# A change to a kernel

A Trainium2 kernel in Tile. Each change is traced through the code before it is run; then its result is given, and at the end why.

## The inputs

From the reference program:

~~~python
D_MODEL = 1024
BATCH = 1
SEQ = 1024
DEPTH = 2
N_A_LAYERS = DEPTH // 2
N_B_LAYERS = DEPTH - N_A_LAYERS
CONV_WIDTH = D_MODEL
CONV_KERNEL = 31
N_HEADS = D_MODEL // 128
HEAD_DIM = 64
V_DIM = 2 * HEAD_DIM
ATTN_WIDTH = N_HEADS * V_DIM
Q_BLOCK = 128
EPS = 1e-6
kernel_name = "yoco_conformer_diffattn_hybrid"
_drawn_inputs = setup_inputs
def setup_inputs(seed: int = 0) -> dict:
    key = jax.random.key(seed)
    ks = jax.random.split(key, 20)
    D, E, K = D_MODEL, CONV_WIDTH, CONV_KERNEL
    nA, nB = N_A_LAYERS, N_B_LAYERS
    nrm = lambda k, shape, fan: jax.random.normal(k, shape, jnp.float32) * fan ** -0.5
    gain = lambda k, shape: 1.0 + 0.02 * jax.random.normal(k, shape, jnp.float32)
    kv_cols = 2 * N_HEADS * HEAD_DIM + ATTN_WIDTH
    q_cols = 2 * N_HEADS * HEAD_DIM + ATTN_WIDTH
    return {
        "x": jax.random.normal(ks[0], (BATCH, SEQ, D), jnp.float32),
        "a_g_pre": gain(ks[1], (nA, D)),
        "a_w_in": nrm(ks[2], (nA, D, 3 * E), D),
        "a_w_dw": nrm(ks[3], (nA, K, E), K),
        "a_b_dw": 0.02 * jax.random.normal(ks[4], (nA, E), jnp.float32),
        "a_ln_g": gain(ks[5], (nA, E)),
        "a_ln_b": 0.02 * jax.random.normal(ks[6], (nA, E), jnp.float32),
        "a_w_out": nrm(ks[7], (nA, E, D), E),
        "a_g_post": gain(ks[8], (nA, D)),
        "kv_g": gain(ks[9], (D,)),
        "w_kv": nrm(ks[10], (D, kv_cols), D),
        "b_g_pre": gain(ks[11], (nB, D)),
        "b_w_in": nrm(ks[12], (nB, D, q_cols), D),
        "b_lambda": 0.1 * jax.random.normal(ks[13], (nB, 4, HEAD_DIM), jnp.float32),
        "b_g_sub": gain(ks[14], (nB, V_DIM)),
        "b_w_out": nrm(ks[15], (nB, ATTN_WIDTH, D), ATTN_WIDTH),
        "b_g_post": gain(ks[16], (nB, D)),
    }
def setup_inputs(seed=0):
    import zlib
    import numpy as np
    out = dict(_drawn_inputs(seed))
    spreads = {}
    factors = {'a_g_post': 2.894,
     'kv_g': 3.344,
     'b_g_pre': 3.347,
     'b_lambda': 5.146,
     'b_g_sub': 4.995,
     'b_g_post': 4.947}
    for name, (base, spread) in spreads.items():
        noise = np.random.default_rng([zlib.crc32(name.encode()), seed]).standard_normal(out[name].shape)
        drawn = base * np.exp(spread * noise) if base else spread * noise
        out[name] = __import__('jax').numpy.asarray(drawn.astype(out[name].dtype))
    for name, factor in factors.items():
        out[name] = (out[name] * factor).astype(out[name].dtype)
    return out
~~~

## The kernel

This version passes the check below. Parts that the changes do not touch are left out, as marked.

~~~python
import math
from contextlib import ExitStack
import concourse.bass as bass
import concourse.tile as tile
from concourse import mybir
from concourse.masks import make_identity
from concourse._compat import with_exitstack
F32 = mybir.dt.float32
F32R = mybir.dt.float32r
I32 = mybir.dt.int32
AF = mybir.ActivationFunctionType
ALU = mybir.AluOpType
AX = mybir.AxisListType
PSUM = bass.MemoryType.PSUM
DRAM = bass.MemoryType.DRAM
P = 128
S = 1024
D = 1024
# ... lines 19 to 35 stand in the diff
    def __init__(self, shape, tag=None, phys=None):
        self.shape, self.tag, self.phys = list(shape), tag, phys
        self.lane = None
        self.hist, self.ops, self.left, self.ends = [], set(), 0, {}
    def __getitem__(self, idx):
        idx = idx if isinstance(idx, tuple) else (idx,)
        box = []
        for i, n in enumerate(self.shape):
            s = idx[i] if i < len(idx) else slice(None)
            if isinstance(s, int):
                box.append((s, s + 1))
            else:
                box.append((s.start or 0, n if s.stop is None else s.stop))
        return View(self, box, [lambda ap: ap[idx]],
                    not all(isinstance(s, slice) for s in idx))
    def all(self):
        return self[tuple(slice(None) for _ in self.shape)]
    def ap(self):
        if self.phys is not None:
            return self.phys
        n = math.prod(self.shape[1:])
        ap = self.tag.phys[self.slot][:, :n]
        if len(self.shape) > 2:
            names = "abcde"[: len(self.shape) - 1]
            ap = ap.rearrange(f"p ({' '.join(names)}) -> p {' '.join(names)}",
                              **dict(zip(names, self.shape[1:])))
        return ap
class View:
    def __init__(self, buf, box, steps, _=False):
        self.buf, self.box, self.steps = buf, box, steps
    def _then(self, fn):
        return View(self.buf, self.box, self.steps + [fn])
    def rearrange(self, pat, **kw):
        return self._then(lambda ap: ap.rearrange(pat, **kw))
    def bitcast(self, dt):
        return self._then(lambda ap: ap.bitcast(dt))
# ... lines 72 to 85 left out
    def __init__(self, name, width, bufs, epoch, dtype=F32, space=None):
        self.name, self.width, self.bufs, self.epoch = name, width, bufs, epoch
        self.dtype, self.space = dtype, space
        self.count, self.next = {}, {}
        self.slots = [({}, i) for i in range(bufs)]
        self.phys = None
# ... lines 92 to 102 left out
TUNE = dict(LOOK=0.14, BG=31502, FS=45301, FS0=1201, CS=86770, EV=157158, WT=0.609, CV0=46679,
# ... lines 104 to 176 left out
class Plan:
    def __init__(self, nc):
        self.nc, self.ops, self.tags, self.shift = nc, [], {}, 0
        self.lane, self.gate, self.floor, self.early, self.label = "A", None, 0, False, ""
    def tag(self, name, width, bufs, epoch=None, dtype=F32, space=None):
        self.tags[name] = Tag(name, width, bufs, epoch, dtype, space)
    def tile(self, tag, *shape, lane=None):
        t = self.tags[tag]
        b = Buf([P, *shape], tag=t)
        b.lane = lane or self.lane
        assert math.prod(shape) <= t.width, (tag, shape)
        return b
    def op(self, alts, fn, reads, writes, nbytes=0, gate=None):
        o = Op()
        o.seq = len(self.ops)
        o.shift, o.floor, o.label = self.shift, self.floor, self.label
        o.alts, o.fn, o.args, o.bytes = alts, fn, (reads, writes), nbytes
        o.early = self.early
        o.deps, o.users, o.allocs, o.bufs, o.table, o.soft, o.cols = set(), [], [], set(), None, set(), 128
        if gate is not None:
            o.deps.add(gate)
        for w, views in ((False, reads), (True, writes)):
            for v in views:
                if not isinstance(v, View):
                    continue
                b = v.buf
                if b.tag is not None and not b.ops:
                    assert w, "read before write"
                    b.order = b.tag.count.get(b.lane, 0)
                    b.tag.count[b.lane] = b.order + 1
                    b.first = o
                    o.allocs.append(b)
                elif b.tag is not None and b.first is not o:
                    o.soft.add(b.first)
                b.ops.add(o)
                o.bufs.add(b)
                keep = []
                for box, p, pw in b.hist:
                    if p is not o and (w or pw) and all(
                            x0 < y1 and y0 < x1 for (x0, x1), (y0, y1) in zip(box, v.box)):
                        o.deps.add(p)
                        if w and all(y0 <= x0 and x1 <= y1
                                     for (x0, x1), (y0, y1) in zip(box, v.box)):
                            continue
                    keep.append((box, p, pw))
                keep.append((v.box, o, w))
                b.hist = keep
        self.ops.append(o)
        return o
    def schedule(self):
# ... lines 227 to 229 left out
        dma = 0.0
# ... lines 231 to 247 left out
        left = {}
# ... lines 249 to 283 left out
        done, order = 0, []
        while done < len(self.ops):
            best = None
            for e in engines:
# ... lines 288 to 309 left out
                if pick is not None:
# ... lines 311 to 314 left out
                    if rush:
                        s, _, pick = min(rush, key=lambda x: x[:2])
# ... lines 317 to 338 left out
            if e == "SP":
                dma = max(s + cost + 650.0, dma) + o.bytes / 360.0
# ... lines 341 to 370 left out
    def emit(self, tc, outer):
# ... lines 372 to 377 left out
        def open_pools(epoch, stack):
            for space in (None, PSUM):
                ts = [t for t in self.tags.values() if t.epoch == epoch and t.space == space]
# ... lines 381 to 385 left out
                for t in ts:
                    t.phys = [pool.tile([P, t.width], t.dtype, name=f"{t.name}_{i}")
# ... lines 388 to 409 left out
    def mm(self, out, pairs, start, stop, cost, gate=None, cols=None):
        k = len(pairs)
        def fn(e, r, w):
            for i in range(k):
                e.matmul(w[0], lhsT=r[2 * i], rhs=r[2 * i + 1], start=start and i == 0,
                         stop=stop and i == k - 1)
        flat = [x for p in pairs for x in p]
        cols = cols or sum(math.prod(b - a for a, b in (y.box if isinstance(y, View) else ((0, P), (0, 1)))[1:])
                   for _, y in pairs)
        out = View(out.buf, out.buf.all().box, out.steps)
        o = self.op([("PE", cost)], fn, flat, [out], 0, gate)
        o.cols = cols * (1 if cost < 400 * k or cols < 200 else 4)
        return o
    def act(self, out, src, func, scale=1.0, bias=0.0, accum=None, psum=False):
        aps = [x for x in (scale, bias) if not isinstance(x, float)]
        cost = 0.833 * out.n + (51 if psum else 93) + 93 * len(aps) + (93 if accum else 0)
        def fn(e, r, w):
            kw = {}
            rest = r[1:]
            kw["scale"] = scale if isinstance(scale, float) else rest.pop(0)
            if not (isinstance(bias, float) and bias == 0.0):
                kw["bias"] = bias if isinstance(bias, float) else rest.pop(0)
            if accum is not None:
                kw["accum_out"] = w[1]
            e.activation(w[0], r[0], func, **kw)
        o = self.op([("ACT", cost)], fn, [src, *aps], [out] + ([accum] if accum else []))
        o.table = {AF.Exp: "exp", AF.Silu: "silu"}.get(func)
        return o
    def copy(self, out, src, psum=False, engines=("ACT",)):
        n = out.n
        cost = {"ACT": 0.833 * n + (51 if psum else 93),
                "DVE": n / (0.96 if psum else 1.92) + 69}
        def fn(e, r, w):
            (e.copy if hasattr(e, "activation") else e.tensor_copy)(w[0], r[0])
        return self.op([(e, cost[e]) for e in engines], fn, [src], [out])
    def tt(self, out, a, b, alu, engines=("DVE",), pool=2.1):
        n = out.n
        cost = {"DVE": n / 0.96 + 69, "POOL": pool * n + 150}
        return self.op([(e, cost[e]) for e in engines],
                lambda e, r, w: e.tensor_tensor(w[0], r[0], r[1], alu), [a, b], [out])
    def ts(self, out, a, s1, s2, o1, o2, fast=False):
        cost = out.n / (1.92 if fast else 0.96) + 69
        sc = [s for s in (s1, s2) if s is not None and not isinstance(s, (int, float))]
        def fn(e, r, w):
            rest = r[1:]
            v = [x if x is None or isinstance(x, (int, float)) else rest.pop(0)
                 for x in (s1, s2)]
            if o2 is None:
                e.tensor_scalar(w[0], r[0], v[0], None, o1)
            else:
                e.tensor_scalar(w[0], r[0], v[0], v[1], o1, o2)
        return self.op([("DVE", cost + 60 * len(sc))], fn, [a, *sc], [out])
    def stt(self, out, a, s, b, o1, o2):
        imm = isinstance(s, float)
        def fn(e, r, w):
            e.scalar_tensor_tensor(w[0], r[0], s if imm else r[2], r[1], o1, o2)
        return self.op([("DVE", out.n / 0.96 + (69 if imm else 129))], fn,
                [a, b] + ([] if imm else [s]), [out])
    def dma(self, out, src, nbytes, gate=None):
# ... lines 469 to 475 stand in the diff
    R = Plan(nc)
    x1_d = Buf([2, P, NT, TH], phys=dr.tile([2, P, NT, TH], F32, name="x1_d"))
# ... lines 478 to 485 stand in the diff
    ones_r = cst.tile([P, P], F32R, name="ones_r")
    nc.vector.tensor_copy(ones_r, ident)
    make_identity(nc, ident)
    warm = cst.tile([P, 1], F32, name="warm")
    nc.vector.memset(warm, 0.0)
    nc.scalar.activation(warm, warm, AF.Exp)
    col_d = cst.tile([P, 1], F32, name="col_d")
    nc.gpsimd.memset(col_d, 1.0 / D)
    col_e = cst.tile([P, 1], F32, name="col_e")
    nc.gpsimd.memset(col_e, 1.0 / P)
    pr = cst.tile([P, C_END], F32, name="pr")
    pr = Buf([P, C_END], phys=pr)
    rn = [Buf([P, TH], phys=cst.tile([P, TH], F32, name=f"rn{t}")) for t in range(2)]
    rt = [Buf([P, 4], phys=cst.tile([P, 4], F32, name=f"rt{t}")) for t in range(2)]
    act = [Buf([P, NT, 2, TH], phys=cst.tile([P, NT, 2, TH], F32R, name=f"act{t}"))
           for t in range(2)]
    R.tag("wraw", 1024, 2)
    R.tag("whl", 2048, 3, dtype=F32R)
    R.tag("tmp", TH, 5)
    R.tag("sm", 4, 24)
    R.tag("sm8", NT, 2)
# ... lines 507 to 526 stand in the diff
        R.tag("vt" + x, 1024, 2 * w - (w == 2), ep, dtype=F32R)
        R.tag("e" + x, w * TH, 5, ep)
        R.tag("at" + x, 1280, w, ep, dtype=F32R)
        R.tag("fx" + x, 1024, 1, ep, dtype=F32R)
        R.tag("dist" + x, w * TH, 1, ep)
        R.tag("og" + x, TH, 2, ep)
# ... lines 533 to 559 stand in the diff
            R.dma(raw[:, ks], src.rearrange("p (k c) -> p k c", c=w)[:, ks], 4 * P * S // parts,
# ... lines 561 to 569 stand in the diff
        cost = 3 * (MM5 if n == TH else MM2)
        for k in range(NT):
            R.mm(out, [(hl[:, w, k, :], a[:, k, x, n0 : n0 + n]) for w, x in THREE],
                 k == 0, k == NT - 1, cost, gate)
    def split(dst, k, src, lo=EITHER):
        R.copy(dst[:, k, 0, :], src)
        R.tt(dst[:, k, 1, :], src, f(dst[:, k, 0, :]), ALU.subtract, lo)
    def rsqrt(v, n, r=None):
        hv, w = (R.tile("sm", n) for _ in range(2))
        r = r or R.tile("sm", n)
        vi, ri = v.all().bitcast(I32), r.all().bitcast(I32)
        R.ts(ri, vi, 1, None, ALU.logical_shift_right, None)
        R.ts(hv.all(), v.all(), -0.5, None, ALU.mult, None)
        R.ts(ri, ri, -1, RSQRT_MAGIC, ALU.mult, ALU.add)
        for _ in range(3):
            R.tt(w.all(), r.all(), r.all(), ALU.mult)
            R.tt(w.all(), w.all(), hv.all(), ALU.mult)
            R.stt(r.all(), w.all(), 1.5, r.all(), ALU.add, ALU.mult)
        return r
    def col_sums(a, colw, tag="o", lane=None):
        m = R.tile(tag, 4, lane=lane)
        for i in range(4):
            R.mm(m[:, i : i + 1], [(a[:, i * P : (i + 1) * P], colw)], True, True, 215.0)
        return m
    def spread(r, dgtag, tag, lane=None):
        cf = R.tile("cf", 2, 4, lane=lane)
        R.copy(cf[:, 0], r, engines=("DVE",))
        R.tt(cf[:, 1], r, f(cf[:, 0]), ALU.subtract)
        dg = R.tile(dgtag, 2, 4, P, lane=lane)
        R.tt(dg.all().rearrange("p x a b -> p (x a) b"),
             ident.unsqueeze(1).to_broadcast([P, 8, P]),
             f(cf.all()).rearrange("p x a -> p (x a)").bc(2, [P, 8, P]), ALU.mult, EITHER)
        rb = R.tile(tag, TH, lane=lane)
        R.mm(rb.all(), [(ones_r, dg[:, x].rearrange("p a b -> p (a b)")) for x in range(2)],
             True, True, 2 * MM5)
        return rb
    def rstd_bc(acc, dgtag, tag, out=None, rcol=None):
        v = R.tile("sm", 4)
        R.ts(v.all(), col_sums(acc, col_d, tag, "S").all(), EPS, None, ALU.add, None)
        rb = spread(rsqrt(v, 4, rcol).all(), dgtag, tag, "S")
        if out is None:
            return rb.all()
        R.copy(out.all(), rb.all(), psum=True)
        return out.all()
    big = ("big0", "big1")
    stat = (("dg0", "pjB"), ("fxa", "pjA"))
# ... lines 616 to 622 stand in the diff
        R.dma(lam.all(), prm[:, C_LAM : C_LAM + 256].rearrange("p (a b c) -> p a b c", a=2, b=2),
              4 * P * 256)
        lv = lam.all()
        R.op([("DVE", 200.0)], lambda e, r, w: e.tensor_tensor(
            w[0], r[0][:, :, 0, :], r[0][:, :, 1, :], ALU.mult), [lv], [prod.all()])
        R.op([("DVE", 200.0)], lambda e, r, w: e.tensor_reduce(w[0], r[0], AX.X, ALU.add),
             [prod.all()], [lsum.all()])
        R.act(lsum.all(), lsum.all(), AF.Exp)
        R.tt(nlam.all(), lsum[:, 1:2], lsum[:, 0:1], ALU.subtract)
        R.ts(nlam.all(), nlam.all(), -LAMBDA_INIT, None, ALU.add, None)
        R.ts(gsub.all(), pr[:, C_GSUB : C_GSUB + 1], 0.5 * (1.0 - LAMBDA_INIT), None, ALU.mult,
             None)
# ... lines 635 to 663 stand in the diff
            R.tt(sq.all(), xh(k), xh(k), ALU.mult, EITHER)
            if k < 2:
                terms.append(sq)
            else:
                R.tt(terms[k % 2].all(), terms[k % 2].all(), sq.all(), ALU.add, EITHER)
        R.early = False
        R.tt(terms[0].all(), terms[0].all(), terms[1].all(), ALU.add, EITHER)
        rstd_bc(terms[0], "dg0", "o", rn[0])
        params()
# ... lines 673 to 681 stand in the diff
        rb = rstd_bc(acc, "dg0", "pjA")
        for k in range(NT):
# ... lines 684 to 764 stand in the diff
        acc = R.tile("acc", TH)
# ... lines 766 to 801 stand in the diff
            last = R.act(y[:, c, :], py.all(), AF.Copy, scale=col(C_GPOST, c), psum=True)
        R.gate = last
        return y, acc
# ... lines 805 to 821 stand in the diff
            R.dma(x1_d[t, :, c, :], y[:, c, :], 4 * P * TH)
        R.label = f"pr{t}"
# ... lines 824 to 830 stand in the diff
            for k in range(NT):
                R.mm(pv[tt // 2][:, tt % 2, :],
                     [(act[t][:, k, x, ts], hv[k // 4][:, w, k % 4, :]) for x, w in THREE],
                     k == 0, k == NT - 1, 3 * MM2, hv[1].done)
        for tt in range(4):
            vo = R.tile("tmp", 2, 2, P)
            R.shift -= TUNE["EV"]
            src = pv[tt // 2][:, tt % 2, :].rearrange("p (j c) -> p j c", j=2)
            hi = vo[:, :, 0, :].bitcast(F32R)
            lo = vo[:, :, 1, :].bitcast(F32R)
            r = rt[t][:, tt : tt + 1]
            R.act(hi, src, AF.Copy, scale=r, psum=True)
            R.stt(lo, src, r, f(hi), ALU.mult, ALU.subtract)
            R.shift += TUNE["EV"]
            R.dma(v_d[2 * hp : 2 * hp + 2, t, :, tt].rearrange("j p u c -> p j u c"), vo.all(),
# ... lines 846 to 852 stand in the diff
        R.shift -= TUNE["EV"]
        R.tt(pz.all(), pz.all(), rn[t].all(), ALU.mult)
        R.act(zs.all(), pz.all(), AF.Tanh, scale=0.5, psum=True)
# ... lines 856 to 890 stand in the diff
    R.gate = gate0
    def make_dist(t):
        BW = (t + 1) * TH
        dist = R.tile("dist" + "ab"[t], BW)
        R.op([("POOL", 1900.0)], lambda e, r, w: e.iota(
            w[0], pattern=[[1, BW]], base=P - BW, channel_multiplier=-1,
            allow_small_or_imprecise_dtypes=True), [], [dist.all()])
        R.op([("POOL", 1300.0)], lambda e, r, w: e.affine_select(
            out=w[0], in_=r[0], pattern=[[-1, BW]], base=BW - P, channel_multiplier=1,
            compare_op=ALU.is_ge, fill=MASK), [dist.all()], [dist.all()])
        return dist
    def halves(c):
        return slice(64 * c, 64 * c + 64), slice(64 - 64 * c, 128 - 64 * c)
    def qkproj(h, t, gates=None):
        R.label = f"qk{t}{h}"
        old, gate = R.gate, None
        if gates is not None:
            R.gate, gate = gates
# ... lines 909 to 915 stand in the diff
        qn = R.tile("tmp", TH)
        R.shift -= TUNE["EV"]
        R.tt(qn.all(), pq.all(), rn[t].all(), ALU.mult)
        for c in range(2):
            own, oth = halves(c)
            R.copy(q_[own, c, :], qn[own])
            R.tt(q_[oth, c, :], qn[own], f(q_[own, c, :]), ALU.subtract, EITHER)
        R.shift += TUNE["EV"]
        ks = []
        if t:
            k_ = R.tile("ks" + x, 2, 2, TH)
# ... lines 927 to 933 stand in the diff
        kn = R.tile("tmp", TH)
        R.shift -= TUNE["EV"]
        R.tt(kn.all(), pk.all(), rn[t].all(), ALU.mult)
        for c in range(2):
            own, oth = halves(c)
            R.copy(k_[own, c, 0, :], kn[own])
            R.tt(k_[own, c, 1, :], kn[own], f(k_[own, c, 0, :]), ALU.subtract, EITHER)
            R.dma(f(k_[oth, c]), f(k_[own, c]), 4 * 64 * 2 * TH)
            if t == 0:
                R.dma(k_d[h, :, c], f(k_[own, c]), 4 * 64 * 2 * TH)
        R.shift += TUNE["EV"]
        ks.append(k_)
        R.gate = old
# ... lines 947 to 949 left out
    def load_head(h, t):
        R.label = f"l{t}{h}"
        x = "ab"[t]
        hf = Half()
        hf.v = []
        for u in range(t + 1):
            v = R.tile("vt" + x, 4, 2, P)
            R.dma(f(v.all()), v_d[h, u], 4 * P * 1024)
            hf.v.append(v)
        hf.z = R.tile("szt" + x, TH)
        R.dma(hf.z.all(), sz_d[h, t], 4 * P * TH)
        return hf
    def scores(h, j, ks, qs, hf, dist):
        R.label = f"s{j}{h}"
        t = j // 2
        x = "ab"[t]
# ... lines 966 to 1000 left out
    def values(h, j, aw, hf):
        R.label = f"o{j}{h}"
        x = "ab"[j // 2]
        if j % 2 == 0:
            hf.og = R.tile("og" + x, TH)
            hf.sq = R.tile("osq" + x, TH)
        o_ps = R.tile("o", 2 * P)
        for kp in range(j + 1):
# ... lines 1009 to 1021 left out
            for i, (kk, qq) in enumerate(blocks):
                k0 = (2 * kp + kk) * P
# ... lines 1024 to 1034 left out
    def finish(h, t, hf):
        R.label = f"f{t}{h}"
# ... lines 1037 to 1045 left out
        rb = spread(r.all(), "fx" + "ab"[t], "t")
# ... lines 1047 to 1054 left out
    def out_first():
        R.label = "c"
        acc = R.tile("accB", TH)
        for c in range(NT):
            R.label = f"c{c}"
            hw = wprep(wBo[c])
            py = R.tile("pj", TH)
# ... lines 1062 to 1064 left out
            else:
                sq = R.tile("tmp", TH)
                R.act(sq.all(), py.all(), AF.Square, psum=True)
                R.tt(acc.all(), acc.all(), sq.all(), ALU.add)
            ys = R.tile("tmp", TH)
            R.act(ys.all(), py.all(), AF.Copy, scale=col(C_BGPOST, c), psum=True)
            R.dma(y_d[:, c, :], ys.all(), 4 * P * TH)
        rb = rn[0]
# ... lines 1073 to 1076 left out
            ys, x1 = R.tile("tmp", TH), R.tile("tmp", TH)
# ... lines 1078 to 1083 left out
    def out_second(gate):
        R.label = "d"
        G = NT // 2
        hw = []
        for i in range(NT):
            hw.append(wprep(wBo2[i], n_k=2, tag="whl" if i < 3 else "hwC", lo=EITHER))
        R.label = "dx"
        gb = R.tile("gb", D)
        R.dma(gb.all(), gpost, 4 * P * D)
        x1 = act[0]
        x1t = R.tile("x1t", NT, TH)
# ... lines 1095 to 1103 left out
        yg = R.tile("yg", 4, 2, TH)
        ss = R.tile("ssC", 4, 2)
# ... lines 1106 to 1110 left out
        def evac(py, tau, half):
            sq = R.tile("sqC", TH)
            R.act(sq.all(), py.all(), AF.Square, accum=ss[:, tau, half : half + 1], psum=True)
            R.tt(yg[:, tau, half, :], py.all(), gb[:, half * TH : (half + 1) * TH], ALU.mult)
        R.label = "dm"
        py = [R.tile(tag, TH) for tag in ("pj", "pj", "pjC", "pjC")]
# ... lines 1117 to 1124 left out
            p1 = R.tile(("pjC", "pjC", "pj", "pj")[tau], TH)
# ... lines 1126 to 1130 left out
                o = R.tile("yr", TH)
# ... lines 1132 to 1135 left out
    def attention(t, gate=None):
        base = R.shift
        def fill(h):
            lane = R.lane
# ... lines 1140 to 1149 left out
            R.op([("DVE", 350.0)], lambda e, r, w: e.tensor_scalar(
                w[0], ident.unsqueeze(1).to_broadcast([P, 2, P]), 0.0, None, ALU.mult), [],
                [a[:, :, 0, :]])
        hs, aw, late = {}, {}, []
        for n in range(2 * NH):
# ... lines 1155 to 1161 left out
            late = []
            if n:
                h1, j1 = (n - 1) // 2, 2 * t + (n - 1) % 2
                values(h1, j1, aw.pop(n - 1), hs[h1])
                if j1 % 2:
                    late = [(h1, t, hs[h1])]
            if n % 2 == 0 and h + 1 < NH:
                fill(h + 1)
                kq[h + 1] = qkproj(h + 1, t)
        values(NH - 1, 2 * t + 1, aw.pop(2 * NH - 1), hs[NH - 1])
        last = R.ops[-1]
        finish(NH - 1, t, hs[NH - 1])
        return last, R.ops[-1]
    def load_act(t):
        for h in range(NH - (DIRECT if t else 0)):
            R.dma(f(act[t][:, h]), go_d[t, :, h], 4 * P * 2 * TH)
    ends = attention(0)
    R.lane, R.gate = "C", None
    load_act(0)
    R.gate = R.ops[-1]
    R.shift += TUNE["CS"]
    gate2, gate3 = out_first()
    R.shift -= TUNE["CS"]
    R.lane, R.gate = "B", gate1
    attention(1, ends)
    R.gate = gate2
    load_act(1)
    out_second(gate3)
    R.emit(tc, ctx)
    return R
def kernel(x, a_g_pre, a_w_in, a_w_dw, a_b_dw, a_ln_g, a_ln_b, a_w_out, a_g_post, kv_g, w_kv,
           b_g_pre, b_w_in, b_lambda, b_g_sub, b_w_out, b_g_post):
    import numpy as np
    import concourse.bacc as bacc
    from concourse.bass_utils import run_bass_kernel_spmd
    def chan(v):
        return np.asarray(v).reshape(NT, P).T
# ... lines 1199 to 1213 stand in the diff
        "wK": tiles(wkv[:, :D]),
        "wV": np.ascontiguousarray(wv.reshape(NH // 2, 2, P, 8 * P)),
        "wB": tiles(np.asarray(b_w_in)[0]),
        "wBo": tiles(np.asarray(b_w_out)[0]),
        "wBo2": np.ascontiguousarray(
            np.asarray(b_w_out)[0].reshape(4, 2, P, 2, TH).transpose(3, 0, 2, 1, 4).reshape(
                NT, P, 2 * TH)),
        "gpost": np.ascontiguousarray(np.broadcast_to(np.asarray(b_g_post), (P, D))),
    }
    nc = bacc.Bacc("TRN2", target_bir_lowering=False, num_devices=1)
    args = [nc.dram_tensor(n, a.shape, mybir.dt.from_np(a.dtype), kind="ExternalInput").ap()
            for n, a in arrays.items()]
    args.append(nc.dram_tensor("outT", (D, TH), F32, kind="ExternalOutput").ap())
    args.append(nc.dram_tensor("out2", (TH, D), F32, kind="ExternalOutput").ap())
    with tile.TileContext(nc) as tc:
        trunk(tc, *args)
    r = run_bass_kernel_spmd(nc, [arrays], core_ids=[0])
    res = r.results[0]
    return np.concatenate([res["outT"].T, res["out2"]], axis=0)[None]
~~~

## The check

Each version is built for the chip and then run in the instruction-level simulator with its race detector on. The run must end, and the outputs must be finite and agree with the reference within bounds. A version can fail by a data race, a semaphore race, a deadlock, NaN or inf, wrong values, a read of memory that it has not written, or a refusal by the build. The simulator fills memory that was never written with NaN and refuses most reads of bytes that still belong to an earlier tile. Tile gives a tile its slot at its first write; tiles of one tag take their slots in the order in which the code first writes them, while other ready work may be reordered; a deadlock over slots is found when the kernel is built.

## Change 1, to the kernel above

~~~diff
--- before.py
+++ after.py
@@ -19,17 +19,20 @@
 NT = 8
 TH = 512
 KW = 31
-HALO = KW - 1
+PH = 8
+GC = P // PH
+SH = 5
+GB = 4
 NH = 8
 EPS = 1e-6
 LAMBDA_INIT = 0.8 - 0.6 * math.exp(-0.3 * 2)
 MASK = -1e37
 RSQRT_MAGIC = 0x5F3759DF
 THREE = ((0, 0), (0, 1), (1, 0))
-C_GPRE, C_BDW, C_LNG, C_LNB, C_GPOST, C_KVG, C_BGPRE, C_BGPOST = range(0, 64, 8)
-C_GSUB = 64
-C_WDW = 65
-C_END = C_WDW + NT * KW
+C_GPRE, C_LNG, C_LNB, C_GPOST, C_KVG, C_BGPRE, C_BGPOST = range(0, 56, 8)
+C_GSUB = 56
+C_BCV = 57
+C_END = C_BCV + 64
 C_LAM = C_END
 DIRECT = 2
 class Buf:
@@ -469,7 +472,7 @@
         return self.op([("SP", 475.0)], lambda e, r, w: e.dma_start(w[0], r[0]), [src], [out], nbytes,
                        gate)
 @with_exitstack
-def trunk(ctx: ExitStack, tc, xT, prm, wA, wAo, wK, wV, wB, wBo, wBo2, gpost, outT, out2):
+def trunk(ctx: ExitStack, tc, xT, xP, wC, prm, wA, wAo, wK, wV, wB, wBo, wBo2, gpost, outT, out2):
     nc = tc.nc
     cst = ctx.enter_context(tc.tile_pool(name="cst", bufs=1))
     dr = ctx.enter_context(tc.tile_pool(name="dr", bufs=1, space=DRAM))
@@ -478,8 +481,10 @@
     v_d = Buf([NH, 2, P, 4, 2, P], phys=dr.tile([NH, 2, P, 4, 2, P], F32, name="v_d"))
     sz_d = Buf([NH, 2, P, TH], phys=dr.tile([NH, 2, P, TH], F32, name="sz_d"))
     go_d = Buf([2, P, NH, 2, TH], phys=dr.tile([2, P, NH, 2, TH], F32, name="go_d"))
-    sza_d = Buf([NT, P, TH], phys=dr.tile([NT, P, TH], F32, name="sza_d"))
+    ca_d = Buf([NT, P, S], phys=dr.tile([NT, P, S], F32, name="ca_d"))
+    cv_d = Buf([NT, P, S], phys=dr.tile([NT, P, S], F32, name="cv_d"))
     k_d = Buf([NH, 64, 2, 2, TH], phys=dr.tile([NH, 64, 2, 2, TH], F32, name="k_d"))
+    w_d = Buf([4 * NH, P, 2 * S], phys=dr.tile([4 * NH, P, 2 * S], F32, name="w_d"))
     y_d = Buf([P, NT, TH], phys=dr.tile([P, NT, TH], F32, name="y_d"))
     ident = cst.tile([P, P], F32, name="ident")
     nc.gpsimd.memset(ident, 1.0)
@@ -507,20 +512,22 @@
     R.tag("pj", TH, 2, space=PSUM)
     R.tag("t", TH, 1, space=PSUM)
     R.tag("o", TH, 1, space=PSUM)
-    R.tag("big0", NT * (HALO + TH), 1, (0, 0))
-    R.tag("sz0", NT * TH, 1, (0, 0))
-    R.tag("whl0", 2048, 2, (0, 0), dtype=F32R)
+    R.tag("wc", GB * SH * P, 2, (0, 0))
+    R.tag("cc", S, 2, (0, 0))
+    R.tag("xq", NT * (P + 4), 2, (0, 0))
+    R.tag("yq", S, 2, (0, 0))
     R.tag("sq0", TH, 3, (0, 0))
-    R.tag("dg0", 1024, 1, (0, 0), dtype=F32R)
-    R.tag("big1", NT * (HALO + TH), 1, (0, 1))
-    R.tag("cv", TH, 2, (0, 1))
-    R.tag("acc", TH, 1, (0, 1))
-    R.tag("pacc", TH, 2, (0, 1))
-    R.tag("prod", TH, 2, (0, 1))
-    R.tag("msum", TH, 1, (0, 1))
-    R.tag("pjA", TH, 2, (0, 1), space=PSUM)
-    R.tag("pjB", TH, 2, (0, 0), space=PSUM)
-    for w, ep in ((1, (1, 1)), (2, (2, 2))):
+    R.tag("sz", NT * TH, 2, (1, 1))
+    R.tag("big0", NT * TH, 1, (0, 1))
+    R.tag("dg0", 1024, 1, (0, 1), dtype=F32R)
+    R.tag("big1", NT * TH, 1, (0, 2))
+    R.tag("acc", TH, 1, (0, 2))
+    R.tag("prod", TH, 2, (0, 2))
+    R.tag("xr", TH, 3, (0, 2))
+    R.tag("msum", TH, 2, (0, 1))
+    R.tag("pjA", TH, 2, (0, 2), space=PSUM)
+    R.tag("pjB", TH, 2, (0, 1), space=PSUM)
+    for w, ep in ((1, (2, 2)), (2, (3, 3))):
         x = "ab"[w - 1]
         R.tag("ks" + x, 4 * TH, 2 * w - (w == 2), ep, dtype=F32R)
         R.tag("qs" + x, 2 * TH, 2, ep, dtype=F32R)
@@ -533,27 +540,33 @@
         R.tag("osq" + x, TH, 1, ep)
         R.tag("szt" + x, TH, w, ep)
         R.tag("s" + x, w * TH, 2, ep, space=PSUM)
-    R.tag("accB", TH, 1, (2, 2))
+    R.tag("accB", TH, 1, (3, 3))
     R.tag("cf", 8, 2, dtype=F32R)
-    R.tag("hwC", 2048, 5, (3, 3), dtype=F32R)
-    R.tag("gb", D, 1, (3, 3))
-    R.tag("x1t", 8 * TH, 1, (3, 3))
-    R.tag("yg", 8 * TH, 1, (3, 3))
-    R.tag("ssC", 8, 1, (3, 3))
-    R.tag("sqC", TH, 2, (3, 3))
-    R.tag("yr", TH, 4, (3, 3))
-    R.tag("pjC", TH, 4, (3, 3), space=PSUM)
+    R.tag("hwC", 2048, 5, (4, 4), dtype=F32R)
+    R.tag("gb", D, 1, (4, 4))
+    R.tag("x1t", 8 * TH, 1, (4, 4))
+    R.tag("yg", 8 * TH, 1, (4, 4))
+    R.tag("ssC", 8, 1, (4, 4))
+    R.tag("sqC", TH, 2, (4, 4))
+    R.tag("yr", TH, 4, (4, 4))
+    R.tag("pjC", TH, 4, (4, 4), space=PSUM)
     f = lambda v: v.bitcast(F32)
-    MM5, MM2 = 215.0, 108.5
-    EITHER = ("DVE", "POOL")
+    MM5, MM2 = 231.0, 117.0
+    EITHER = ("DVE",)
     def col(base, k):
         return pr[:, base + k : base + k + 1]
-    def wprep(src, gain=None, n_k=NT, k0=0, tag="whl", lo=("POOL",), parts=1):
+    kept = set()
+    def wprep(src, gain=None, n_k=NT, k0=0, tag="whl", lo=("DVE",), parts=1, keep=None):
         w = S // n_k
         sh, R.shift = R.shift, R.shift - TUNE["WP"]
         lb, R.label = R.label, R.label + "w"
-        raw = R.tile("wraw", n_k, w)
-        hl = R.tile(tag, 2, n_k, w)
+        wl = "W" if R.lane in "BF" and tag == "whl" else R.lane
+        hl = R.tile(tag, 2, n_k, w, lane=wl)
+        if keep is not None and keep in kept:
+            hl.done = R.dma(f(hl.all()).rearrange("p u k c -> p (u k c)"), w_d[keep], 2 * 4 * P * S, R.gate)
+            R.shift, R.label = sh, lb
+            return hl
+        raw = R.tile("wraw", n_k, w, lane=wl)
         n = n_k // parts
         for a in range(0, n_k, n):
             ks = slice(a, a + n)
@@ -561,9 +574,12 @@
                   R.gate)
             if gain is not None:
                 g = gain[0][:, gain[1] + k0 : gain[1] + k0 + n_k].bc(2, [P, n_k, w])
-                R.tt(raw.all(), raw.all(), g, ALU.mult, ("POOL",), 1.665)
+                R.tt(raw.all(), raw.all(), g, ALU.mult)
             R.copy(hl[:, 0, ks], raw[:, ks])
             hl.done = R.tt(hl[:, 1, ks], raw[:, ks], f(hl[:, 0, ks]), ALU.subtract, lo)
+        if keep is not None:
+            kept.add(keep)
+            R.dma(w_d[keep], f(hl.all()).rearrange("p u k c -> p (u k c)"), 2 * 4 * P * S)
         R.shift, R.label = sh, lb
         return hl
     def proj(out, hl, a, n0=0, n=TH, gate=None):
@@ -616,7 +632,6 @@
     nlam = Buf([P, 1], phys=cst.tile([P, 1], F32, name="nlam"))
     gsub = Buf([P, 1], phys=cst.tile([P, 1], F32, name="gsub"))
     def params():
-        R.ts(pr[:, C_WDW:C_END], pr[:, C_WDW:C_END], 0.5, None, ALU.mult, None)
         lam = R.tile("tmp", 2, 2, 64)
         prod = R.tile("tmp", 2, 64)
         lsum = R.tile("sm", 2)
@@ -635,29 +650,29 @@
     cb = [None, None]
     msum = [None, None]
     sz = [None, None]
+    rA = [None, None]
     def start_first():
-        cb[0] = R.tile(big[0], NT, HALO + TH)
-        xh = lambda k: cb[0][:, k, HALO:]
+        cb[0] = R.tile(big[0], NT, TH)
+        xh = lambda k: cb[0][:, k, :]
         def load(k):
-            R.dma(xh(k), xT[k * P : (k + 1) * P, :TH], 4 * P * TH)
+            R.dma(xh(k), xP[k * P : (k + 1) * P, :TH], 4 * P * TH)
         def prep(k):
             R.act(act[0][:, k, 0, :], xh(k), AF.Copy, scale=col(C_GPRE, k))
             R.stt(act[0][:, k, 1, :], xh(k), col(C_GPRE, k), f(act[0][:, k, 0, :]), ALU.mult,
                   ALU.subtract)
         R.early = True
-        R.dma(pr[:, :C_BDW], prm[:, :C_BDW], 4 * P * C_BDW)
+        R.dma(pr[:, :C_LNG], prm[:, :C_LNG], 4 * P * C_LNG)
         load(0)
         prep(0)
         hb = wprep(wA[NT], lo=EITHER, parts=2)
         for k in range(1, 4):
             load(k)
             prep(k)
-        ha = wprep(wA[0], tag="whl0", lo=EITHER, parts=2)
+        ha = wprep(wA[0], lo=EITHER, parts=2)
         for k in range(4, NT):
             load(k)
             prep(k)
-        R.dma(pr[:, C_BDW:], prm[:, C_BDW:C_END], 4 * P * (C_END - C_BDW))
-        R.op([("POOL", 400.0)], lambda e, r, w: e.memset(w[0], 0.0), [], [cb[0][:, :, 0:HALO]])
+        R.dma(pr[:, C_LNG:], prm[:, C_LNG:C_END], 4 * P * (C_END - C_LNG))
         terms = []
         for k in range(NT):
             sq = R.tile("sq0", TH)
@@ -673,9 +688,10 @@
         return rn[0], hb, ha
     def start_second():
         R.label = "start1"
-        xh = lambda k: cb[1][:, k, HALO:]
+        cb[1] = R.tile(big[1], NT, TH)
+        xh = lambda k: cb[1][:, k, :]
         for k in range(NT):
-            R.dma(xh(k), xT[k * P : (k + 1) * P, TH:], 4 * P * TH)
+            R.dma(xh(k), xP[k * P : (k + 1) * P, TH:], 4 * P * TH)
         acc = R.tile("sq0", TH)
         for k in range(NT):
             sq_add(0, acc, k, xh(k))
@@ -684,81 +700,74 @@
             R.label = f"x{k}"
             R.stt(xh(k), xh(k), col(C_GPRE, k), rb, ALU.mult, ALU.mult)
             split(act[1], k, xh(k))
-    def ab(t, c, rb=None, hb=None, ha=None):
+    def ab(t, c, cc, hb, ha):
         R.label = f"ab{t}{c}"
-        hb = hb or wprep(wA[NT + c])
-        pb_ = R.tile("pjA" if t else "pj", TH)
+        rb = None if t else rn[0]
+        pb_ = R.tile("pj", TH)
         proj(pb_.all(), hb, act[t])
-        ha = ha or wprep(wA[c], tag="whl" if t else "whl0")
         sg = R.tile("tmp", TH)
         if rb is None:
             R.act(sg.all(), pb_.all(), AF.Tanh, scale=0.5, psum=True)
         else:
             R.tt(sg.all(), pb_.all(), rb.all(), ALU.mult)
             R.act(sg.all(), sg.all(), AF.Tanh, scale=0.5)
-        pa_ = R.tile("pjA" if t else "pjB", TH)
+        pa_ = R.tile("pjA", TH)
         proj(pa_.all(), ha, act[t])
-        R.stt(cb[t][:, c, HALO:], sg.all(), 1.0, pa_.all(), ALU.add, ALU.mult)
+        o = cc[:, t * TH : (t + 1) * TH]
+        R.stt(o, sg.all(), 1.0, pa_.all(), ALU.add, ALU.mult)
         if rb is not None:
-            R.tt(cb[t][:, c, HALO:], cb[t][:, c, HALO:], rb.all(), ALU.mult, EITHER)
-        if t == 0:
-            R.act(cb[1][:, c, 0:HALO], cb[0][:, c, TH : TH + HALO], AF.Copy)
-    def conv(cs, t):
-        R.label = f"cv{t}{cs[0]}"
-        pt, sh = TUNE[f"PT{t}"], TUNE[f"CV{t}"]
-        R.shift += sh
-        accs = {}
-        for c in cs:
-            pacc = R.tile("pacc", TH)
-            accs[c] = pacc.all()
-            for j in range(pt):
-                w = col(C_WDW + c * KW, j)
-                src = cb[t][:, c, j : j + TH]
-                if j == 0:
-                    R.act(pacc.all(), src, AF.Copy, scale=w)
-                else:
-                    pd = R.tile("prod", TH)
-                    R.act(pd.all(), src, AF.Copy, scale=w)
-                    R.tt(pacc.all(), pacc.all(), pd.all(), ALU.add, ("POOL",))
-        R.label = f"cd{t}{cs[0]}"
-        d = [R.tile("cv", TH).all() for _ in cs]
-        for j in range(pt, KW):
-            for i, c in enumerate(cs):
-                w = col(C_WDW + c * KW, j)
-                src = cb[t][:, c, j : j + TH]
-                if j == pt:
-                    R.ts(d[i], src, w, col(C_BDW, c), ALU.mult, ALU.add, fast=True)
-                    continue
-                if j == KW - 1:
-                    R.tt(d[i], d[i], accs[c], ALU.add)
-                R.stt(src if j == KW - 1 else d[i], src, w, d[i], ALU.mult, ALU.add)
-        for c in cs:
+            R.tt(o, o, rb.all(), ALU.mult)
+    def conv(c, cc):
+        R.label = f"cv{c}"
+        R.dma(ca_d[c], cc.all(), 4 * P * S)
+        xq = R.tile("xq", NT, P + 4)
+        R.op([("POOL", 250.0)], lambda e, r, w: e.memset(w[0], 0.0), [], [xq[:, :, 0:4]])
+        for s in range(PH):
+            R.dma(xq[s * GC : (s + 1) * GC, :, 4:],
+                  ca_d[c, :, s * P : (s + 1) * P].rearrange("(g a) n -> a g n", a=GC), 4 * GC * S)
+        yq = R.tile("yq", NT, P)
+        for g0 in range(0, NT, GB):
+            wc = R.tile("wc", GB, SH, P)
+            R.dma(wc.all().rearrange("p a b c -> p (a b c)"),
+                  wC[c * (NT // GB) + g0 // GB], 4 * P * GB * SH * P)
+            ps = R.tile("pjB", GB, P)
+            for i in range(GB):
+                R.mm(ps[:, i, :], [(wc[:, i, m, :], xq[:, g0 + i, 4 - m : 4 - m + P])
+                                   for m in range(SH)], True, True, SH * 4 * P / 2.4,
+                     cols=4 * SH * P)
+            for i in range(GB):
+                R.act(yq[:, g0 + i, :], ps[:, i, :], AF.Identity, scale=0.5,
+                      bias=col(C_BCV, c * NT + g0 + i), psum=True)
+        for s in range(PH):
+            R.dma(cv_d[c, :, s * P : (s + 1) * P].rearrange("(g a) n -> a g n", a=GC),
+                  yq[s * GC : (s + 1) * GC], 4 * GC * S)
+        for t in range(2):
+            R.dma(cb[t][:, c, :], cv_d[c, :, t * TH : (t + 1) * TH], 4 * P * TH)
             if c == 1:
                 msum[t] = R.tile("msum", TH)
-                R.tt(msum[t].all(), cb[t][:, 0, HALO:], cb[t][:, 1, HALO:], ALU.add, EITHER)
+                R.tt(msum[t].all(), cb[t][:, 0, :], cb[t][:, 1, :], ALU.add)
             elif c > 1:
-                R.tt(msum[t].all(), msum[t].all(), cb[t][:, c, HALO:], ALU.add, EITHER)
-        R.shift -= sh
+                R.tt(msum[t].all(), msum[t].all(), cb[t][:, c, :], ALU.add)
     def zproj():
-        sz[0] = R.tile("sz0", NT, TH)
+        for t in range(2):
+            sz[t] = R.tile("sz", NT, TH)
         for c in range(NT):
             R.label = f"z{c}"
             hz = wprep(wA[2 * NT + c])
-            pz = R.tile("pjA", TH)
-            proj(pz.all(), hz, act[0])
-            R.tt(sz[0][:, c, :], pz.all(), rn[0].all(), ALU.mult)
-            R.act(sz[0][:, c, :], sz[0][:, c, :], AF.Silu)
-            pz = R.tile("pjA", TH)
-            proj(pz.all(), hz, act[1])
-            zs = R.tile("tmp", TH)
-            R.act(zs.all(), pz.all(), AF.Silu, psum=True)
-            R.dma(sza_d[c], zs.all(), 4 * P * TH)
-    SPARE = ("cv", "pacc") * 4
+            for t in range(2):
+                pz = R.tile("pjA", TH)
+                proj(pz.all(), hz, act[t])
+                z = sz[t][:, c, :]
+                if t == 0:
+                    R.tt(z, pz.all(), rn[0].all(), ALU.mult)
+                    R.act(z, z, AF.Silu)
+                else:
+                    R.act(z, pz.all(), AF.Silu, psum=True)
     def sq_add(t, acc, k, src, psum=False):
         if k == 0:
             R.act(acc.all(), src, AF.Square, psum=psum)
         else:
-            sq = R.tile("prod" if t else "sq0", TH, lane="S")
+            sq = R.tile("prod" if R.late else "sq0", TH, lane="S")
             R.act(sq.all(), src, AF.Square, psum=psum)
             R.tt(acc.all(), acc.all(), sq.all(), ALU.add, EITHER)
     def sq_sum(t, get):
@@ -766,36 +775,48 @@
         for k in range(NT):
             sq_add(t, acc, k, get(k))
         return acc
-    def lnorm(t):
-        R.label = f"ln{t}"
-        mu = R.tile("pjA" if t else "pjB", TH, lane="S")
-        R.mm(mu.all(), [(ones_r.bitcast(F32), msum[t].all())], True, True, 860.0)
+    def lnorm():
+        rb = [None, None]
+        R.late = True
+        for t in range(2):
+            R.label = f"ln{t}"
+            mu = R.tile("pjB", TH, lane="S")
+            R.mm(mu.all(), [(ones_r.bitcast(F32), msum[t].all())], True, True, 860.0)
+            for c in range(NT):
+                v = cb[t][:, c, :]
+                R.stt(v, mu.all(), -1.0 / D, v, ALU.mult, ALU.add)
+            rb[t] = rstd_bc(sq_sum(t, lambda k: cb[t][:, k, :]), "dg0", "pjB", rn[t])
         for c in range(NT):
-            v = cb[t][:, c, HALO:]
-            R.stt(v, mu.all(), -1.0 / D, v, ALU.mult, ALU.add)
-        rb = rstd_bc(sq_sum(t, lambda k: cb[t][:, k, HALO:]), *stat[t], rn[t])
-        for c in range(NT):
-            R.label = f"ln{t}{c}"
-            v = cb[t][:, c, HALO:]
-            if t == 0:
-                z = sz[0][:, c, :]
-            else:
-                zt = R.tile(SPARE[c], TH)
-                R.dma(zt.all(), sza_d[c], 4 * P * TH)
-                z = zt.all()
-            o = R.tt(v, v, rb, ALU.mult, EITHER)
-            if c == 0:
-                R.gate = o
-            R.act(v, v, AF.Silu, scale=col(C_LNG, c), bias=col(C_LNB, c))
-            R.tt(v, v, z, ALU.mult, EITHER)
-            split(act[t], c, v)
+            for t in range(2):
+                R.label = f"ln{t}{c}"
+                v = cb[t][:, c, :]
+                o = R.tt(v, v, rb[t], ALU.mult)
+                if c == 0 and t == 0:
+                    R.gate = o
+                R.act(v, v, AF.Silu, scale=col(C_LNG, c), bias=col(C_LNB, c))
+                R.tt(v, v, sz[t][:, c, :], ALU.mult)
+        for t in range(2):
+            for c in range(NT):
+                R.label = f"sp{t}{c}"
+                for x in range(2):
+                    dst = act[t][:, c, x, :].rearrange("p (n s) -> p s n", s=PH)
+                    for u in range(2):
+                        src = cb[u][:, c, :].rearrange("p (s n) -> p s n", s=PH // 2)._then(
+                            lambda ap: ap[:, :, 64 * t : 64 * t + 64])
+                        d = dst._then(lambda ap, u=u: ap[:, 4 * u : 4 * u + 4])
+                        if x == 0:
+                            R.copy(d, src)
+                        else:
+                            hi = f(act[t][:, c, 0, :]).rearrange("p (n s) -> p s n", s=PH)._then(
+                                lambda ap, u=u: ap[:, 4 * u : 4 * u + 4])
+                            R.tt(d, src, hi, ALU.subtract)
     def ymm(t):
         R.label = f"y{t}"
         y = R.tile(big[t], NT, TH)
         acc = R.tile("acc", TH)
         for c in range(NT):
             R.label = f"y{t}{c}"
-            hw = wprep(wAo[c], tag="whl" if t else "whl0")
+            hw = wprep(wAo[c])
             py = R.tile("pjA" if t else ("pj", "pjB")[c % 2], TH)
             proj(py.all(), hw, act[t])
             sq_add(t, acc, c, py.all(), True)
@@ -805,17 +826,13 @@
     def ypost(t, y, acc):
         R.label = f"post{t}"
         rb = rstd_bc(acc, *stat[t], rn[t])
-        x0 = R.tile("sz0", NT, TH, lane="Z") if t == 0 else None
-        xs = []
-        for c in range(NT):
-            xr = R.tile(SPARE[c], TH).all() if t else x0[:, c, :]
-            R.dma(xr, xT[c * P : (c + 1) * P, t * TH : (t + 1) * TH], 4 * P * TH)
-            xs.append(xr)
         acc = R.tile("acc", TH)
         for c in range(NT):
             R.label = f"p{t}{c}"
             R.tt(y[:, c, :], y[:, c, :], rb, ALU.mult, EITHER)
-            R.tt(y[:, c, :], y[:, c, :], xs[c], ALU.add, EITHER)
+            xr = R.tile("xr", TH)
+            R.dma(xr.all(), xT[c * P : (c + 1) * P, t * TH : (t + 1) * TH], 4 * P * TH)
+            R.tt(y[:, c, :], y[:, c, :], xr.all(), ALU.add, EITHER)
             split(act[t], c, y[:, c, :])
             R.label = f"ps{t}{c}"
             sq_add(t, acc, c, y[:, c, :])
@@ -824,7 +841,7 @@
         rstd_bc(acc, *stat[t], rn[t], rt[t])
     def vproj(hp, t):
         R.label = f"v{t}{hp}"
-        hv = [wprep(wV[hp, kh], (pr, C_KVG), 4, 4 * kh) for kh in range(2)]
+        hv = [wprep(wV[hp, kh], (pr, C_KVG), 4, 4 * kh, keep=3 * NH + 2 * hp + kh) for kh in range(2)]
         pv = [R.tile("pj", 2, 2 * P) for _ in range(2)]
         for tt in range(4):
             ts = slice(tt * P, (tt + 1) * P)
@@ -846,7 +863,7 @@
                   4 * P * TH)
     def zbproj(h, t):
         R.label = f"zb{t}{h}"
-        hz = wprep(wB[NH + h], (pr, C_BGPRE))
+        hz = wprep(wB[NH + h], (pr, C_BGPRE), keep=NH + h)
         pz = R.tile("pj", TH)
         proj(pz.all(), hz, act[t])
         zs = R.tile("tmp", TH)
@@ -856,35 +873,22 @@
         R.stt(zs.all(), zs.all(), 1.0, pz.all(), ALU.add, ALU.mult)
         R.shift += TUNE["EV"]
         R.dma(sz_d[h, t], zs.all(), 4 * P * TH)
-    pairs = [(0, 1), (2, 3), (4, 5), (6, 7)]
     R.floor = 1 << 30
+    R.late = False
     rb0, *first = start_first()
     R.floor = len(R.ops)
-    cb[1] = R.tile(big[1], NT, HALO + TH)
-    for i in range(4):
-        for c in pairs[i]:
-            ab(0, c, rb0, *(first if c == 0 else ()))
-        if i == 0:
-            start_second()
-        if i:
-            conv(pairs[i - 1], 0)
-    conv(pairs[3], 0)
-    R.lane = "Z"
-    R.shift += TUNE["ZS"]
+    start_second()
+    for c in range(NT):
+        R.label = f"w{c}"
+        hb, ha = first if c == 0 else (wprep(wA[NT + c]), wprep(wA[c]))
+        cc = R.tile("cc", S)
+        for t in range(2):
+            ab(t, c, cc, hb, ha)
+        conv(c, cc)
     zproj()
-    R.shift -= TUNE["ZS"]
-    R.lane = "A"
-    lnorm(0)
+    lnorm()
     ypost(0, *ymm(0))
     gate0 = R.gate
-    R.gate = None
-    R.lane = "Z"
-    for c in range(NT):
-        ab(1, c)
-    R.lane = "A"
-    for i in range(4):
-        conv(pairs[i], 1)
-    lnorm(1)
     ypost(1, *ymm(1))
     gate1 = R.gate
     R.lane = "B"
@@ -909,7 +913,7 @@
         x = "ab"[t]
         gq = R.tile("sm8", NT)
         R.ts(gq.all(), pr[:, C_BGPRE : C_BGPRE + NT], 0.125 * 2.0 ** (h + 1), None, ALU.mult, None)
-        hq = wprep(wB[h], (gq, 0))
+        hq = wprep(wB[h], (gq, 0), keep=h)
         q_ = R.tile("qs" + x, 2, TH)
         pq = R.tile("pj", TH)
         proj(pq.all(), hq, act[t], gate=gate)
@@ -927,7 +931,7 @@
             for side in halves(0):
                 R.dma(f(k_[side]), k_d[h], 4 * P * 2 * TH)
             ks.append(k_)
-        hk = wprep(wK[h], (pr, C_KVG))
+        hk = wprep(wK[h], (pr, C_KVG), keep=2 * NH + h)
         k_ = R.tile("ks" + x, 2, 2, TH)
         pk = R.tile("pj", TH)
         proj(pk.all(), hk, act[t])
@@ -1199,15 +1203,30 @@
     def tiles(w):
         w = np.asarray(w).reshape(NT, P, -1, P)
         return np.ascontiguousarray(w.transpose(2, 1, 0, 3).reshape(w.shape[2], P, NT * P))
-    taps = np.asarray(a_w_dw)[0].reshape(KW, NT, P).transpose(2, 1, 0).reshape(P, NT * KW)
+    taps = np.asarray(a_w_dw)[0]
+    wc = np.zeros((NT, NT, PH, GC, SH, PH, GC), np.float32)
+    tc_ = taps.reshape(KW, NT, NT, GC)
+    a_ = np.arange(GC)
+    for m in range(SH):
+        for r in range(PH):
+            for s in range(PH):
+                d = PH * m + r - s
+                if 0 <= d < KW:
+                    wc[:, :, s, a_, m, r, a_] = tc_[KW - 1 - d]
+    wc = wc.reshape(NT, NT // GB, GB, P, SH * P).transpose(0, 1, 3, 2, 4)
+    bcv = np.asarray(a_b_dw)[0].reshape(64, GC).T
+    bcv = np.broadcast_to(bcv, (PH, GC, 64)).reshape(P, 64)
     lam = np.broadcast_to(np.asarray(b_lambda)[0].reshape(1, 256), (P, 256))
     prm = np.ascontiguousarray(np.concatenate(
-        [chan(a_g_pre), chan(a_b_dw), chan(a_ln_g), chan(a_ln_b), chan(a_g_post), chan(kv_g),
-         chan(b_g_pre), chan(b_g_post), np.asarray(b_g_sub).reshape(P, 1), taps, lam], axis=1))
+        [chan(a_g_pre), chan(a_ln_g), chan(a_ln_b), chan(a_g_post), chan(kv_g),
+         chan(b_g_pre), chan(b_g_post), np.asarray(b_g_sub).reshape(P, 1), bcv, lam], axis=1))
     wkv = np.asarray(w_kv)
     wv = wkv[:, D:].reshape(2, 4, P, NH // 2, 2 * P).transpose(3, 0, 2, 1, 4)
     arrays = {
         "xT": np.ascontiguousarray(np.asarray(x)[0].T),
+        "xP": np.ascontiguousarray(
+            np.asarray(x)[0].T.reshape(D, S // PH, PH).transpose(0, 2, 1).reshape(D, S)),
+        "wC": np.ascontiguousarray(wc.reshape(NT * (NT // GB), P, GB * SH * P)),
         "prm": prm,
         "wA": tiles(np.asarray(a_w_in)[0]),
         "wAo": tiles(np.asarray(a_w_out)[0]),
~~~

### Trace

1. Hunks in order.
- Constants: `PH=8`, `GC=16`, `SH=5`, `GB=4`; `C_GSUB=56`, `C_BCV=57`, `C_END=121`.
- `trunk` gains `xP`, `wC`; DRAM `ca_d`, `cv_d`, `w_d` replace `sza_d`.
- Tags: new `wc`, `cc`, `xq`, `yq`, `sz`, `xr`; five epochs; PSUM `pjA` (0,2), `pjB` (0,1).
- `EITHER` becomes DVE only; `wprep` gains lane "W" and the cache `keep` through `w_d`.
- `params` drops the 0.5 on the taps.
- `start_first` and `start_second` load from `xP`; the halo memset goes.
- `ab` writes `cc`; `conv` becomes fp32 matmuls via `ca_d`, `xq`, `wc`, `pjB`, `yq`, `cv_d`.
- `zproj` keeps both halves in `sz`; `sq_add` picks by `R.late`.
- `lnorm` handles both halves and un-permutes into `act[t]`.
- `ymm` uses `whl`; `ypost` uses `xr`.
- `keep` in `vproj`, `zbproj`, `qkproj`; new driver loop; host `wc`, `bcv`, `xP`.

2. Token order. `xP` column `s*128+n` holds token `8n+s`. Half 0 holds phases 0 to 3 and half 1 phases 4 to 7. Norm and projections are per column, so the order does not matter before `conv`. `ab(0)` scales by `rn[0]`, and `act[1]` is normalised in `start_second`. Both agree.

3. Convolution indices. `xq[s*16+a, g, 4+n]` holds channel `c*128+g*16+a` at token `8n+s`. Shift m reads column `4-m+n`, which is token `8(n-m)+s`; the output token is `8n+r`, so the delay is `d = 8m+r-s`, the host formula. For d=30, r=0: m=4, s=2, inside `SH=5`. For d=0, r=7: m=0, s=7. The tap is `KW-1-d`; the old code gave tap j delay `30-j`. Columns 0:4 are memset, and 4:132 are written by eight DMAs over all 128 partitions. In `wc[:, :, s, a_, m, r, a_]` the advanced indices are adjacent, so the slice is (8,8,16), equal to `tc_[..]`. The weight row is (s,a) and the column (r,a). `bcv[r*16+a, c*8+g]` is the bias of the right channel, and `scale=0.5` replaces the removed tap halving. The convolution is right.

4. PSUM groups in `conv`. `ps` is one bank, 4×128 fp32. Each i runs five matmuls with start on the first and stop on the last. The Trainium skill, "TensorE: Matmul & The Clock Gate", states that matmuls start and end in program order, and each group is one plan op, so no two groups are open together. A start clears bits and leaves data, so finished groups survive. `mm` widens the box to the whole tile, so the four ACT reads follow all four groups.

5. PSUM banks. Permanent: `pj` 2, `t` 1, `o` 1. Epochs 0 and 1 add `pjA` 2 and `pjB` 2, total 8. Epoch 2: `pjA` 2 and `sa` 2, total 8. Epoch 3: `sb` 2×2 banks, total 8. Epoch 4: `pjC` 4, total 8. It fits.

6. SBUF, epoch 0, KiB per partition. Constants: `act` 64, `rn` 4, `ident`, `ones_r`, `pr` about 1.5. Permanent tags: `wraw` 8, `whl` 24, `tmp` 10, small about 1. Sum about 112.5. Epoch 0 tags: `wc` 20, `cc` 8, `xq` 8.25, `yq` 8, `sq0` 6, `big0` 16, `dg0` 4, `big1` 16, `acc` 2, `prod` 4, `xr` 6, `msum` 4, total 102.25. The sum is about 214.75 KiB. The old epoch 0 was `big0` 17, `sz0` 16, `whl0` 16, `sq0` 6, `dg0` 4, `big1` 17, `cv` 4, `acc` 2, `pacc` 4, `prod` 4, `msum` 2, total 92, giving 204.5.

7. Bytes for step 6. New epoch 0 tags: 20480+8192+8448+8192+6144+16384+4096+16384+2048+4096+6144+4096 = 104704. Fixed: `act` 65536, `rn` 4096, `wraw` 8192, `whl` 24576, `tmp` 10240, `ident` and `ones_r` 1024, `pr` 484, total 114148 before the small tiles. Sum 218852 bytes, 213.7 KiB. The Trainium skill, "SBUF — State Buffer", gives 224 KiB active and about 208 KiB (212992 bytes) usable after the descriptor scratch. The excess is at least 5860 bytes. The old version: 114148+764 for the larger `pr`, plus 94080 (both `big` tags at 17344 bytes), about 209000, under the limit and close to it. `open_pools` allocates every slot with `pool.tile([P, t.width], ...)`. The tags with ranges (0,0), (0,1), (0,2) all include epoch 0. When pools open and close stands in left-out lines, but a tile only takes its slot at its first write.

8. Does late slot assignment rescue it? `acc`, `prod` and `xr` (12288 bytes) are first written in `lnorm` and `ypost`, after the (0,0) tiles are finished. Their pool also holds `big1`, written in `start_second`, so it is open in epoch 0. Whether the pool reserves the whole sum on opening is not printed. If it does, the build runs out of space. Epoch 1: 114148 + `sz` 32768 + (16384+4096+4096) + (16384+2048+4096+6144) = 200164, which fits.

9. The closure in `lnorm`. `src` is built with `lambda ap: ap[:, :, 64 * t : 64 * t + 64]`. `u` is bound by default argument in the other lambdas, `t` is not. `View.steps` are stored and applied later, since `ap()` needs `tag.phys`, set in `emit`. `t` is a local of `lnorm`, which ends with t=1. At emit every `src` reads n in 64:128. For t=0, `act[0]` should hold tokens `8n+s` with n in 0:64; it receives tokens 512 to 1023. Shapes stay [128,4,64], and every byte is written, so nothing is refused or uninitialised. `ymm(0)` then projects second-half activations and `ypost(0)` adds first-half `xT`. The output is finite and wrong in half 0, and half 1 through its keys and values. The lambda in `sq_sum(t, lambda k: ...)` is called at once and is safe.

10. Ordering of the un-permute. The boxes of `src` cover `cb[u][:, c, :]`, and `ymm` reuses the `big` slots after these reads. Writes to `act[t]` follow the `zproj` reads through `hist`.

11. Cache `w_d`. Keys: q 0 to 7, z 8 to 15, k 16 to 23, v 24 to 31, all within `4*NH`. Gains do not depend on t. The read of `w_d[keep]` depends on the earlier store through `Buf.hist`, and both sides are F32, so no cast. On the cached path `gq` is written and unused, which is harmless. Lane handling in the scheduler is left out.

12. Slots. `hb` and `ha` hold two of three `whl` slots over both halves. `prod` with `R.late` is live in epochs 1 and 2; `sq0` is used only before. `dg0` and `pjB` serve `stat[0]` in epoch 1. `ypost(1)` uses `fxa` and `pjA` in epoch 2. No cycle shows in printed lines.

13. Ranking. Two faults stand. The epoch 0 sum exceeds about 208 KiB by near 6 KB and would be met first, at build, if each pool reserves all its slots together; that depends on unprinted pool lines. The late-bound `t` of step 9 follows from printed lines on every schedule once the build succeeds. The forecast is finite wrong values, with a refusal for space as the alternative.

Verdict before the run: it gives wrong values (chance of passing: 5 in 100).

### Result

The version was refused by the build.

~~~text
ValueError: Not enough space for pool "e(0, 0)s" with 50.25 kb per partition, max_allocated=0 in MemoryType.SB. There was 43.25 kb per partition left
  Pool allocated at kernel.py:387
  line 1248, in kernel: trunk(tc, *args)
~~~

## Trying a fix

Steps 6 to 8 found it: `wc`, `cc`, `xq`, `yq` and `sq0` make the 50.25 of pool "e(0, 0)s", against 43.25 left. A repair must free 7; halving `GB` frees 10 and keeps both `wc` slots. Step 9's late-bound `t` is mended too.

~~~diff
--- before.py
+++ after.py
@@ -23,5 +23,5 @@
 GC = P // PH
 SH = 5
-GB = 4
+GB = 2
 NH = 8
 EPS = 1e-6
@@ -803,5 +803,5 @@
                     for u in range(2):
                         src = cb[u][:, c, :].rearrange("p (s n) -> p s n", s=PH // 2)._then(
-                            lambda ap: ap[:, :, 64 * t : 64 * t + 64])
+                            lambda ap, t=t: ap[:, :, 64 * t : 64 * t + 64])
                         d = dst._then(lambda ap, u=u: ap[:, 4 * u : 4 * u + 4])
                         if x == 0:
~~~

The pool falls to 40.25 of 43.25. `wC`, its index, the `ps` tile and the group loop all follow `GB`, so the convolution is unchanged. Later epochs need 32, 61, 94 and 88 against about 43, 67, 95 and 95, so they should fit. Binding `t` gives each half its own tokens. What remains is a slot cycle among the lanes or an error in unprinted scheduling, which the early refusal hid. Chance of passing: 77 in 100.

The patched version passed the check.

The run confirms that the smaller pool fits and that nothing behind the refusal fails; the patched version was not run on a chip. It cures the space fault. The binding of `t` was never tested alone, so its need is not proven by a run. The patch gives up transfer size: four `wc` loads per `conv` in place of two, each feeding half the matmuls. One slot each for `cc` and `yq` would also free 8 KiB, but that form was not run.

## Why change 1 failed

The deciding rule comes from `open_pools`: `pool.tile([P, t.width], ...` makes every slot of every tag of one epoch range, so a pool needs room for its whole sum on opening, whenever its tiles are first written. The Trainium skill, "SBUF — State Buffer", gives the limit. Before the change the smaller set of tags fitted under it.

For the unbound `t` the rule is that a lambda stored in `View.steps` reads a loop variable when it is applied at emit. No run executed the unbound form.

On a chip. The build refuses this version, so no program exists and nothing reaches a chip.

The trace in hindsight. Step 7 found the excess, "at least 5860 bytes"; the message gives 7168, the rest likely small tiles left out of the sum. Its remark "a tile only takes its slot at its first write" concerns which slot a tile gets, not the room a pool needs. Step 8 built on it: "Whether the pool reserves the whole sum on opening is not printed." Yet the printed line of `open_pools` makes all the slots, so `acc`, `prod` and `xr` take room beside `big1` from epoch 0. The lines that open the pools are left out, but the message bears this out: about 208 KiB less step 7's fixed tiles and the 52 KiB of the ranges (0,1) and (0,2) leaves about 44.5 KiB before the small tiles, close to the 43.25 it reports. Step 13 saw that the build fault would be met first, yet forecast the wrong values.

The patched version keeps the PSUM tags that step 5 totals, and those totals hold. Step 7 has one slip: the old `pr` had 313 columns against 121, so it was 768 bytes larger, not 764, which leaves the total of about 209000 unchanged. Step 3 is right on `wc[:, :, s, a_, m, r, a_]`: the indices lie together, and the shape is (8,8,16).

To carry over. When a change adds or widens pool tags, sum width times slots over every tag whose epoch range covers the same epoch, however late its first write, add the constants and the permanent tags, and compare with about 208 KiB per partition. An excess found there ranks before any fault that needs the kernel to run.
